# A change to a kernel

A Trainium2 kernel in Tile. Each change is traced through the code before it is run; then its result is given, and at the end why.

## The inputs

From the reference program:

~~~python
D_MODEL = 1024
BATCH = 1
SEQ = 256
DEPTH = 2
N_GROUPS = 4
GROUP_WIDTH = D_MODEL // N_GROUPS
MIX_WIDTH = N_GROUPS * GROUP_WIDTH
HEAD_DIM = 64
GROUP_HEADS = GROUP_WIDTH // HEAD_DIM
N_IN_SLICES = 10
ROPE_THETA = 10000.0
MOBA_BLOCK = 256
MOBA_TOPK = 3
MOBA_QCHUNK = 16
DILATED_CONFIGS = ((128, 1), (512, 4), (2048, 16))
GMLP_CHUNK = 128
GMLP_GROUPS = 4
CONV_WIDTH = 31
D_FF_DENSE = 2816
N_EXPERTS = 8
TOP_K = 2
D_FF_EXPERT = 3584
MOE_ROW_BLOCK = 256
N_DENSE_LAYERS = (DEPTH + 1) // 2
N_MOE_LAYERS = DEPTH // 2
NORM_EPS = 1e-6
NEG_INF = -1e30
ATTN_SCALE = HEAD_DIM ** -0.5
kernel_name = 'hybrid_moba_dilated_gmlp_conformer_moe_block'
~~~

The reference program's inputs, by name, type and shape:

~~~text
x: float32 [1, 256, 1024]
c: float32 [1, 1024]
positions: int32 [1, 256]
ada_w: float32 [2, 1024, 6144]
ada_b: float32 [2, 6144]
mix_pre_g: float32 [2, 1024]
mix_post_g: float32 [2, 1024]
ffn_pre_g: float32 [2, 1024]
ffn_post_g: float32 [2, 1024]
w_in: float32 [2, 1024, 2560]
w_out: float32 [2, 1024, 1024]
group_out_g: float32 [2, 4, 256]
gmlp_ws: float32 [2, 4, 128, 128]
gmlp_b: float32 [2, 4, 128]
conv_w: float32 [2, 31, 256]
conv_b: float32 [2, 256]
conv_ln_g: float32 [2, 256]
conv_ln_b: float32 [2, 256]
ffn_w_gate: float32 [1, 1024, 2816]
ffn_w_up: float32 [1, 1024, 2816]
ffn_w_down: float32 [1, 2816, 1024]
router_w: float32 [1, 1024, 8]
router_b: float32 [1, 8]
moe_w_gate: float32 [1, 8, 1024, 3584]
moe_w_up: float32 [1, 8, 1024, 3584]
moe_w_down: float32 [1, 8, 3584, 1024]
~~~

## The kernel

This version passes the check below. Parts that the changes do not touch are left out, as marked.

~~~python
import math
from contextlib import ExitStack, contextmanager
import numpy as _np
import concourse.bass as bass
import concourse.tile as tile
from concourse import mybir
from concourse._compat import with_exitstack
F = mybir.dt.float32
FR = mybir.dt.float32r
I32 = mybir.dt.int32
AF = mybir.ActivationFunctionType
OP = mybir.AluOpType
P = 128
D = 1024
S = 256
KC = D // P
NL = 2
EPS = 1e-6
HD = 64
NE = 8
FF = 2816
FE = 3584
CW = 31
UN = 2048
HU = UN // 2
RAW = 3
RAW2 = 6
HL = 6
NPOOL = 12
RAW1 = 1
F1 = 2
OVER = 1
AHEAD = 2
MAN = {mybir.EngineType.Pool}
BIG = 3.0e38
ADA_V = tuple((1, s) for s in range(6))
VEC = {}
_o = 0
for _n, _w in (("c", KC), ("ada_b", NL * 6 * KC), ("mix_pre", NL * KC), ("ffn_pre", NL * KC),
               ("mix_post", NL * KC), ("ffn_post", NL * KC), ("group_g", NL * KC),
               ("conv_w", NL * 2 * CW), ("conv_b", NL * 2), ("gmlp_b", NL * 4), ("router", KC * NE),
               ("freq", 32)):
    VEC[_n] = (_o, _w)
    _o += _w
NV = _o
CON, CON2 = {}, {}
for _c, _l in ((CON, (("ident", P), ("ones", P), ("upper", P), ("iota", P), ("lower", 2 * NE * NE))),
               (CON2, (("tri", P), ("maskA", S), ("maskB", S)))):
    _o = 0
    for _n, _w in _l:
        _c[_n] = (_o, _w)
        _o += _w
    _c[None] = _o
NCON, NCON2 = CON.pop(None), CON2.pop(None)
ROWS = {}
_o = 0
for _n, _w in (("ln_g", NL * S), ("ln_b", NL * S)):
    ROWS[_n] = (_o, _w)
    _o += _w
NROW = _o
def fr(ap):
    return ap.bitcast(FR)
@with_exitstack
def kernel_body(ctx: ExitStack, tc: tile.TileContext, a: dict):
    nc = tc.nc
    V, A, G, T, SY = nc.vector, nc.scalar, nc.gpsimd, nc.tensor, nc.sync
    const = ctx.enter_context(tc.tile_pool(name="const", bufs=1))
    rawp = ctx.enter_context(tc.tile_pool(name="rawp", bufs=RAW))
    hip = ctx.enter_context(tc.tile_pool(name="hip", bufs=HL))
    lop = ctx.enter_context(tc.tile_pool(name="lop", bufs=HL))
    small = ctx.enter_context(tc.tile_pool(name="small", bufs=3))
    mmp = ctx.enter_context(tc.tile_pool(name="mmp", bufs=4, space=bass.MemoryType.PSUM))
    trp = ctx.enter_context(tc.tile_pool(name="trp", bufs=2, space=bass.MemoryType.PSUM))
    accp = ctx.enter_context(tc.tile_pool(name="accp", bufs=2, space=bass.MemoryType.PSUM))
    gatep = ctx.enter_context(tc.tile_pool(name="gatep", bufs=1))
    sqp = ctx.enter_context(tc.tile_pool(name="sqp", bufs=1))
    hTp = ctx.enter_context(tc.tile_pool(name="hTp", bufs=1))
    early = ExitStack()
    pre = early.enter_context(tc.tile_pool(name="pre", bufs=1))
    rawp1 = early.enter_context(tc.tile_pool(name="rawp1", bufs=RAW1))
    con = const.tile([P, NCON], F, name="con")
    con2 = pre.tile([P, NCON2], F, name="con2")
    vec = pre.tile([P, NV], F, name="vec")
    rows = pre.tile([P, NROW], F, name="rows")
    rbias = const.tile([P, NE], F, name="rbias")
    posi = const.tile([P, 2], I32, name="posi")
    x = const.tile([P, 2, D], F, name="x")
    gw = pre.tile([P, NL, 4, P], F, name="gw")
    half_ = const.tile([P, 4], F, name="half")
    G.memset(half_, -0.5)
    def cn(n):
        o, w = CON[n] if n in CON else CON2[n]
        return (con if n in CON else con2)[:, o:o + w]
    def vc(n, i, w=KC):
        o = VEC[n][0] + i
        return vec[:, o:o + w]
    ident, ones = cn("ident"), cn("ones")
    def mm_t(name):
        return mmp.tile([P, 512], F, name=name, tag="mm")
    def tr_t(name):
        return trp.tile([P, 4, P], F, name=name, tag="tr")
    def acc_t(name):
        return accp.tile([P, 512], F, name=name, tag="acc")
    ring = {"n": 0, "pool": rawp1, "bufs": RAW1, "ready": []}
    def load(src):
        if ring["ready"]:
            return ring["ready"].pop(0)
        i = ring["n"] % (RAW + (ring["bufs"] if ring["pool"] else 0))
        ring["n"] += 1
        t = (rawp if i < RAW else ring["pool"]).tile([P, UN], F, name="raw", tag="raw")
        SY.dma_start(t, src)
        return t
    def part(raw, i):
        hi = hip.tile([P, HU], F, name="hi", tag="hi")
        lo = lop.tile([P, HU], F, name="lo", tag="lo")
        A.copy(fr(hi), raw[:, i * HU:(i + 1) * HU])
        V.tensor_sub(fr(lo), raw[:, i * HU:(i + 1) * HU], hi)
        return hi, lo
    def split(src):
        raw = load(src)
        return [part(raw, i) for i in range(2)]
    done = []
    @contextmanager
    def behind():
        with ExitStack() as s:
            for ins in done:
                s.enter_context(tc.issue_after(ins.ins))
            yield
    units = []
    ahead = {"half": 0, "raw": None, "parts": {}, "taken": 0}
    def half(n=1):
        for _ in range(n):
            u, i = divmod(ahead["half"], 2)
            if u >= len(units):
                return
            if i == 0:
                ahead["raw"] = load(units[u])
            ahead["parts"].setdefault(u, []).append(part(ahead["raw"], i))
            ahead["half"] += 1
    def take():
        u = ahead["taken"]
        ahead["taken"] += 1
        return ahead["parts"].pop(u)
    def mms(todo):
        for ps, xh, xl, w, off, n, first, last in todo:
            hi, o = w[off // HU][0], off % HU
            T.matmul(ps, fr(xh), fr(hi[:, o:o + n]), start=first, stop=False)
            T.matmul(ps, fr(xl), fr(hi[:, o:o + n]), start=False, stop=False)
        for ps, xh, xl, w, off, n, first, last in todo:
            lo, o = w[off // HU][1], off % HU
            T.matmul(ps, fr(xh), fr(lo[:, o:o + n]), start=False, stop=last)
    def rsqrt(dst, ms, k, mul, add):
        t = small.tile([P, k], F, name="nt", tag="nt")
        if isinstance(mul, float):
            ins = V.tensor_scalar(t, ms, mul, add, op0=OP.mult, op1=OP.add)
        else:
            ins = V.scalar_tensor_tensor(t, ms, add, mul, op0=OP.add, op1=OP.add)
        G.tensor_tensor(dst, t, half_[:, :k], op=OP.pow)
        return ins
    def meansq(dst, src, n, of):
        junk = sqp.tile([P, n], F, name="junk", tag="junk")
        return A.activation(junk, src, AF.Square, scale=of ** -0.5, accum_out=dst)
    sil = pre.tile([P, KC], F, name="sil")
    sil32 = pre.tile([P, KC, 32], F, name="sil32")
    sc = pre.tile([P, 2, 2, 32], F, name="sc")
    mod = const.tile([P, NL, 6, KC], F, name="mod")
    def silu_c():
        V.tensor_scalar(sil, vc("c", 0), 0.5, None, op0=OP.mult)
        th = small.tile([P, KC], F, name="cth", bufs=1)
        A.activation(th, sil, AF.Tanh)
        V.scalar_tensor_tensor(sil, th, 1.0, sil, op0=OP.add, op1=OP.mult)
        V.tensor_copy(sil32, sil[:, :, None].to_broadcast([P, KC, 32]))
    def angles():
        with tc.tile_pool(name="ang", bufs=1) as angp:
            posf = angp.tile([P, 2], F, name="posf")
            V.tensor_copy(posf, posi)
            ang = angp.tile([P, 2, 32], F, name="ang")
            for b in range(2):
                V.tensor_scalar(ang[:, b, :], vc("freq", 0, 32), posf[:, b:b + 1], None, op0=OP.mult)
            MAGIC = 12582912.0
# ... lines 181 to 183 left out
            for i, ph in enumerate((0.25, 0.0)):
                k = angp.tile([P, 2, 32], F, name=f"k{i}")
# ... lines 186 to 188 left out
                r = angp.tile([P, 2, 32], F, name=f"r{i}")
# ... lines 190 to 196 left out
    def ada_done(l, s):
        m = mod[:, l, s, :]
        V.tensor_add(m, m, vc("ada_b", (l * 6 + s) * KC))
        if s in (1, 4):
            V.scalar_tensor_tensor(m, m, 1.0, vc("mix_pre" if s == 1 else "ffn_pre", l * KC),
                                   op0=OP.add, op1=OP.mult)
        elif s in (2, 5):
            V.tensor_mul(m, m, vc("mix_post" if s == 2 else "ffn_post", l * KC))
    def ada_v(l, ss):
        for s in ss:
            for u in range(4):
                raw = load(a["ada_w"][l, s, u])
                for j in range(2):
                    k = 2 * u + j
                    junk = spare["pool"].tile([P, D], F, name="ajunk", tag="ajunk", bufs=1)
                    V.tensor_tensor_reduce(junk, raw[:, j * D:(j + 1) * D], spare["sil"], 1.0, 0.0, OP.mult, OP.add,
                                           accum_out=mod[:, l, s, k:k + 1])
                if u == 3:
                    ada_done(l, s)
                yield
    def ada_t(l, s, bank, raws=None):
        ps = bank("aps")
        for u in range(4):
            raw = raws[u] if raws else load(a["ada_w"][l, s, u])
            for j in range(2):
                for n in range(2):
                    o = 32 * (2 * j + n)
                    T.matmul(ps[o:o + 32, :], sil32[:, 2 * u + j, :], raw[:, j * D + n * 512:j * D + (n + 1) * 512],
                             start=u == 0, stop=u == 3, tile_position=(0, o))
            yield
        acc = pre.tile([P, 512], F, name="arow", tag="arow")
        A.copy(acc, ps)
        yield
        tp = tr_t("aps2")
        for k in range(4):
            T.transpose(tp[:, k, :], acc[:, k * P:(k + 1) * P], ident)
        V.tensor_reduce(mod[:, l, s, :].rearrange("p (n k) -> p n k", n=2),
                        tp.rearrange("p k (j n c) -> p n k j c", j=2, n=2)[:, :, :, :, 0],
                        axis=mybir.AxisListType.X, op=OP.add)
        ada_done(l, s)
        yield
    def in_rows(g, cols):
        for n in range(2):
            ps = tr_t("gps")
            for k in range(4):
                dg = small.tile([P, P], F, name="diag", tag="diag")
                V.tensor_scalar(dg, ident, cols[:, 4 * n + k:4 * n + k + 1], None, op0=OP.mult)
                T.matmul(ps[:, k, :], ones, dg, start=True, stop=True)
            A.copy(g[:, n * 512:(n + 1) * 512], ps.rearrange("p a b -> p (a b)"))
    def gate_rows(l, s):
        g = gatep.tile([P, D], F, name="gate", tag="gate")
        in_rows(g, mod[:, l, s, :])
        return g
    def prenorm(l, f):
        hT = [hTp.tile([P, KC, S], F, name=f"hT{i}", tag=f"hT{i}") for i in range(2)]
        xn = {}
        def scale(b):
            st = small.tile([P, 4], F, name="pst", tag="pst")
            for n in range(2):
                sq = meansq(st[:, n:n + 1], x[:, b, n * 512:(n + 1) * 512], 512, D)
            rsqrt(st[:, 2:3], st[:, 0:1], 1, st[:, 1:2], EPS)
            xn[b] = sqp.tile([P, D], F, name="xn", tag="k4", bufs=2)
            for g in range(2):
                sl = slice(g * 512, (g + 1) * 512)
                ins = V.tensor_scalar(xn[b][:, sl], x[:, b, sl], st[:, 2:3], None, op0=OP.mult)
            return ins, sq
        def turn(b):
            hf = sqp.tile([P, KC, P], F, name="hfl", tag="k4", bufs=2)
            for g in range(2):
                ps = tr_t("xps")
                for k in range(4):
                    T.transpose(ps[:, k, :], xn[b][:, (4 * g + k) * P:(4 * g + k + 1) * P], ident)
                sl = (slice(None), slice(4 * g, 4 * g + 4), slice(b * P, (b + 1) * P))
                fl = hf[:, 4 * g:4 * g + 4, :]
                for k in range(4):
                    kk = 4 * g + k
                    sc_, sh_ = mod[:, l, 3 * f + 1, kk:kk + 1], mod[:, l, 3 * f, kk:kk + 1]
                    if g:
                        A.activation(fl[:, k, :], ps[:, k, :], AF.Identity, scale=sc_, bias=sh_)
                    else:
                        V.tensor_scalar(fl[:, k, :], ps[:, k, :], sc_, sh_, op0=OP.mult, op1=OP.add)
                A.copy(fr(hT[0][sl]), fl)
                V.tensor_sub(fr(hT[1][sl]), fl, hT[0][sl])
        return hT, scale, turn
    def firstnorm(l, f, pool):
        hT, scale, _ = prenorm(l, f)
        xT = pool.tile([P, KC, S], F, name="xT0")
        def before():
            for b in range(2):
                st = small.tile([P, 4], F, name="pst", tag="pst")
                for n in range(2):
                    meansq(st[:, n:n + 1], x[:, b, n * 512:(n + 1) * 512], 512, D)
                rsqrt(st[:, 2:3], st[:, 0:1], 1, st[:, 1:2], EPS)
                xn = sqp.tile([P, D], F, name="xn", tag="k4", bufs=2)
                for g in range(2):
                    sl = slice(g * 512, (g + 1) * 512)
                    V.tensor_scalar(xn[:, sl], x[:, b, sl], st[:, 2:3], None, op0=OP.mult)
                for g in range(2):
                    ps = tr_t("xps")
                    for k in range(4):
                        T.transpose(ps[:, k, :], xn[:, (4 * g + k) * P:(4 * g + k + 1) * P], ident)
                    V.tensor_copy(xT[:, 4 * g:4 * g + 4, b * P:(b + 1) * P], ps)
        def after():
            for g in range(4):
                fl = sqp.tile([P, 2, S], F, name="fl", tag="k4", bufs=2)
                ks = slice(2 * g, 2 * g + 2)
                for k in range(2):
                    kk = 2 * g + k
                    sc_, sh_ = mod[:, l, 3 * f + 1, kk:kk + 1], mod[:, l, 3 * f, kk:kk + 1]
                    if k % 2:
                        A.activation(fl[:, k, :], xT[:, kk, :], AF.Identity, scale=sc_, bias=sh_)
                    else:
                        V.tensor_scalar(fl[:, k, :], xT[:, kk, :], sc_, sh_, op0=OP.mult, op1=OP.add)
                A.copy(fr(hT[0][:, ks, :]), fl)
                V.tensor_sub(fr(hT[1][:, ks, :]), fl, hT[0][:, ks, :])
        return hT, before, after
    def postnorm(b, y, g, out=None):
        st = small.tile([P, 4], F, name="qst", tag="qst")
        tt = sqp.tile([P, D], F, name="pnt", tag="k4", bufs=2)
        for n in range(2):
            meansq(st[:, n:n + 1], y[n], 512, D)
            sl = slice((1 - n) * 512, (2 - n) * 512)
            V.tensor_mul(tt[:, sl], y[1 - n], g[:, sl])
        rsqrt(st[:, 2:3], st[:, 0:1], 1, st[:, 1:2], EPS)
        for n in range(2):
            sl = slice(n * 512, (n + 1) * 512)
            V.scalar_tensor_tensor(x[:, b, sl], tt[:, sl], st[:, 2:3], x[:, b, sl], op0=OP.mult, op1=OP.add)
            if out is not None:
                SY.dma_start(out[:, sl], x[:, b, sl])
    def finish(last, y, g, scale, turn, fill=()):
        last(0)
        postnorm(0, y(0), g())
        done[:] = scale(0)
        last(1)
        turn(0)
        with behind():
            half()
        for fn in fill[:F1]:
            fn()
        postnorm(1, y(1), g())
        with behind():
            half()
        done[:] = scale(1)
        def rest():
            turn(1)
            for fn in fill[F1:]:
                fn()
        return rest
    def mixer(l, hT, pending, scale, turn, spare):
        with ExitStack() as s:
            mp = s.enter_context(tc.tile_pool(name=f"mx{l}", bufs=1))
            m2 = s.enter_context(tc.tile_pool(name=f"mx2{l}", bufs=2))
            mix = mp.tile([P, 2, D], F, name="mix")
            qk = mp.tile([P, 2, 4, S], F, name="qk", tag="qk")
            qkT = [qk[:, i] for i in range(2)]
            vs = mp.tile([P, 2, 512], F, name="vs")
            xp = mp.tile([P, 2, CW - 1 + S], F, name="xp")
            G.memset(xp[:, :, :CW - 1], 0.0)
            ps = {}
            at = {}
            def proj(n, b, u, w):
                if u == 0:
                    ps[n, b] = mm_t("proj")
                for j in (0, 2):
                    mms([(ps[n, b], hT[0][:, 4 * u + jj, b * P:(b + 1) * P], hT[1][:, 4 * u + jj, b * P:(b + 1) * P], w,
                          jj * 512, 512, u + jj == 0, 4 * u + jj == KC - 1) for jj in (j, j + 1)])
            def rope_a(i, b):
                t1 = m2.tile([P, 8, 2, 32], F, name="t1", tag="w5", bufs=3)
                t2 = m2.tile([P, 8, 2, 32], F, name="t2", tag="w5", bufs=3)
                for f, t in enumerate((t1, t2)):
                    V.tensor_tensor(t.rearrange("p h j i -> p (h j) i"),
                                    ps[1 + i, b].rearrange("p (g i) -> p g i", g=16),
                                    sc[:, f, b, None, :].to_broadcast([P, 16, 32]), op=OP.mult)
                r = m2.tile([P, 8, 2, 32], F, name="roped", tag="w5", bufs=3)
                for j in range(2):
                    V.tensor_tensor(r[:, :, j, :], t1[:, :, j, :], t2[:, :, 1 - j, :], op=OP.add if j else OP.subtract)
                at["rope", i, b] = r
            def rope_b(i, b):
                tp = tr_t("qkp")
                rf = at["rope", i, b].rearrange("p h j i -> p (h j i)")
                for k in range(4):
                    T.transpose(tp[:, k, :], rf[:, k * P:(k + 1) * P], ident)
                A.copy(qkT[i][:, :, b * P:(b + 1) * P], tp)
            def cin_a(b):
                tg = m2.tile([P, S], F, name="tg", tag="w2", bufs=4)
                A.activation(tg, ps[0, b][:, S:], AF.Tanh, scale=0.5)
                at["gl", b] = m2.tile([P, S], F, name="gl", tag="w2", bufs=4)
                V.scalar_tensor_tensor(at["gl", b], tg, 1.0, ps[0, b][:, :S], op0=OP.add, op1=OP.mult)
            def cin_b(b):
                tp = tr_t("glp")
                for h in range(2):
                    T.transpose(tp[:, h, :], at["gl", b][:, h * P:(h + 1) * P], ident)
                A.activation(xp[:, :, CW - 1 + b * P:CW - 1 + (b + 1) * P], tp[:, :2, :], AF.Copy, scale=0.5)
            cy = [mp.tile([P, S], F, name=f"cy{h}") for h in range(2)]
            def taps():
                cg = [mp.tile([P, S], F, name=f"cg{h}") for h in range(2)]
                for t in range(CW):
                    for h in range(2):
                        w = vec[:, VEC["conv_w"][0] + (l * 2 + h) * CW + t:][:, :1]
                        if t >= CW - NPOOL:
                            continue
                        src = xp[:, h, t:t + S]
                        if t == 0:
                            V.tensor_scalar(cy[h], src, w, vc("conv_b", l * 2 + h, 1), op0=OP.mult, op1=OP.add)
                            for tg in range(CW - NPOOL, CW):
                                wb = vec[:, VEC["conv_w"][0] + (l * 2 + h) * CW + tg:][:, :1].to_broadcast([P, S])
                                if tg == CW - NPOOL:
                                    G.tensor_tensor(cg[h], xp[:, h, tg:tg + S], wb, op=OP.mult)
                                else:
                                    p = m2.tile([P, S], F, name="cp", tag="cp")
                                    G.tensor_tensor(p, xp[:, h, tg:tg + S], wb, op=OP.mult)
                                    G.tensor_tensor(cg[h], cg[h], p, op=OP.add)
                        else:
                            V.scalar_tensor_tensor(cy[h], src, w, cy[h], op0=OP.mult, op1=OP.add)
                        yield
                for h in range(2):
                    V.tensor_add(cy[h], cy[h], cg[h])
                    yield
            def cout_a(b):
                if b == 0:
                    at["cst"] = mp.tile([P, 2, 6], F, name="cst")
                    at["cmv"] = mp.tile([P, 2, 2], F, name="cmv")
                    at["crs"] = mp.tile([P, 2], F, name="crs")
                st, mv, rs = at["cst"], at["cmv"], at["crs"]
                tp = tr_t("cvp")
                for h in range(2):
                    T.transpose(tp[:, h, :], cy[h][:, b * P:(b + 1) * P], ident)
                V.bn_stats(st[:, b, :], tp[:, :2, :].rearrange("p a b -> p (a b)"))
                V.bn_aggr(mv[:, b, :], st[:, b, :])
                rsqrt(rs[:, b:b + 1], mv[:, b, 1:2], 1, 1.0, EPS)
                z = m2.tile([P, S], F, name="cz", tag="w2", bufs=4)
                V.tensor_scalar(z, tp[:, :2, :].rearrange("p a b -> p (a b)"), mv[:, b, 0:1], rs[:, b:b + 1],
# ... lines 429 to 431 left out
                tz = m2.tile([P, S], F, name="tz", tag="w2", bufs=4)
                A.activation(tz, z, AF.Tanh)
                V.scalar_tensor_tensor(mix[:, b, 3 * S:], tz, 1.0, z, op0=OP.add, op1=OP.mult)
            def vcopy(b):
                A.copy(vs[:, b, :], ps[4, b])
            def score(i, b, hs):
                nk = (b + 1) * P
                mask = cn("maskB" if i else "maskA")[:, S - nk:]
                if hs[0] == 0:
                    at["nm", i, b] = small.tile([P, 4], F, name="nm", tag="nm")
                    at["den", i, b] = small.tile([P, 8], F, name="den", tag="den", bufs=4)
                    at["pr", i, b] = mp.tile([P, 4, nk], F, name="pr", tag=f"pr{b}")
                nm, den, pr = at["nm", i, b], at["den", i, b], at["pr", i, b]
                for h in hs:
                    sc_ = acc_t("scores")
                    lh = slice((h % 2) * HD, (h % 2) * HD + HD)
                    T.matmul(sc_[:, :nk], qkT[i][lh, h // 2, b * P:(b + 1) * P], qkT[i][lh, 2 + h // 2, :nk],
                             start=True, stop=True)
                    s_ = m2.tile([P, S], F, name="s_", tag="w2", bufs=4)
                    V.tensor_tensor_reduce(s_[:, :nk], sc_[:, :nk], mask, -0.125, BIG, OP.add, OP.min,
                                           accum_out=nm[:, h:h + 1])
                    A.activation(pr[:, h, :nk], s_[:, :nk], AF.Exp, bias=nm[:, h:h + 1], scale=-1.0,
                                 accum_out=den[:, h:h + 1])
            def probs(i, b):
                pr = at["pr", i, b]
                pt = at["pt", i, b] = m2.tile([P, 4 * (b + 1), P], F, name="pt", tag=f"pt{b}")
                for g in range(b + 1):
                    tp = tr_t("ptp")
                    for j in range(4):
                        h, kb = divmod(4 * g + j, b + 1)
                        T.transpose(tp[:, j, :], pr[:, h, kb * P:(kb + 1) * P], ident)
                    A.copy(pt[:, 4 * g:4 * g + 4, :], tp)
            def values(i, b):
                pt, den = at["pt", i, b], at["den", i, b]
                o = acc_t("o")
                for h in range(4):
                    for kb in range(b + 1):
                        T.matmul(o[:, h * HD:(h + 1) * HD], pt[:, h * (b + 1) + kb, :],
                                 vs[:, kb, i * S + h * HD:i * S + (h + 1) * HD], start=kb == 0, stop=kb == b)
                V.reciprocal(den[:, 4:], den[:, :4])
                V.tensor_mul(mix[:, b, i * S:(i + 1) * S].rearrange("p (h d) -> p h d", h=4),
                             o[:, :S].rearrange("p (h d) -> p h d", h=4),
                             den[:, 4:, None].to_broadcast([P, 4, HD]))
            def gmlp_a(b):
                if b == 0:
                    at["gst"] = mp.tile([P, 2, 6], F, name="gst")
                    at["gmv"] = mp.tile([P, 2, 2], F, name="gmv")
                    at["grs"] = mp.tile([P, 2], F, name="grs")
                    at["gel"] = mp.tile([P, 2, 512], F, name="gel")
                st, mv, rs, gel = at["gst"], at["gmv"], at["grs"], at["gel"]
                p = ps[3, b]
                sq = m2.tile([P, 512], F, name="gsq", tag="w5", bufs=3)
                A.activation(sq, p, AF.Square, scale=math.sqrt(0.044715))
                V.scalar_tensor_tensor(sq, sq, 1.0, p, op0=OP.add, op1=OP.mult)
                A.activation(sq, sq, AF.Tanh, scale=math.sqrt(2 / math.pi))
                V.scalar_tensor_tensor(gel[:, b, :], sq, 1.0, p, op0=OP.add, op1=OP.mult)
                V.bn_stats(st[:, b, :], gel[:, b, S:])
                V.bn_aggr(mv[:, b, :], st[:, b, :])
                rsqrt(rs[:, b:b + 1], mv[:, b, 1:2], 1, 1.0, 4 * EPS)
            def gmlp_b(b):
                mv, rs, gel = at["gmv"], at["grs"], at["gel"]
                vn = m2.tile([P, S], F, name="vn", tag="w2", bufs=4)
                V.tensor_scalar(vn, gel[:, b, S:], mv[:, b, 0:1], rs[:, b:b + 1], op0=OP.subtract, op1=OP.mult)
                z = acc_t("z")
                for g in range(4):
                    T.matmul(z[:, g * HD:(g + 1) * HD], gw[:, l, g, :], vn[:, g * HD:(g + 1) * HD],
                             start=True, stop=True)
                zb = m2.tile([P, S], F, name="zb", tag="w2", bufs=4)
# ... lines 500 to 504 left out
            def group_a(g, b):
                st = small.tile([P, 2], F, name="mst", tag="mst")
                m = mix[:, b, g * S:(g + 1) * S]
                meansq(st[:, 0:1], m, S, S)
                rsqrt(st[:, 1:2], st[:, 0:1], 1, 1.0, EPS)
                V.tensor_scalar(m, m, st[:, 1:2], None, op0=OP.mult)
            def group_b(g, b):
                m = mix[:, b, g * S:(g + 1) * S]
                if not mT:
                    mT[0] = mp.tile([P, KC, S], F, name="mTh", tag="qk")
                    mT[1] = mp.tile([P, KC, S], F, name="mTl")
# ... lines 516 to 518 left out
                for k in range(2):
                    kk = 2 * g + k
                    gg = vc("group_g", l * KC + kk, 1)
                    h_ = mT[0][:, kk, b * P:(b + 1) * P]
                    A.activation(fr(h_), tp[:, k, :], AF.Copy, scale=gg)
                    V.scalar_tensor_tensor(fr(mT[1][:, kk, b * P:(b + 1) * P]), tp[:, k, :], gg, h_,
                                           op0=OP.mult, op1=OP.subtract)
            acc = {}
            def out_proj(g, b, w, first, last):
                if first:
                    acc[b] = [mm_t("wo2") for _ in range(2)]
                for k in range(2):
                    sl = (slice(None), 2 * g + k, slice(b * P, (b + 1) * P))
                    mms([(acc[b][n], mT[0][sl], mT[1][sl], w, k * D + n * 512, 512, first and k == 0,
                          last and k == 1) for n in range(2)])
            conv = taps()
            def tap(n):
                for _ in range(n):
                    next(conv, None)
            gt = {}
            def gate():
                gt[0] = gate_rows(l, 2)
# ... lines 541 to 559 left out
            def slot(j):
                for fn, *args in side.get(j, []):
                    fn(*args)
                with ExitStack() as first:
                    if j < 4:
                        first.enter_context(behind())
                    for fn in spare.get(j, []):
                        fn()
                    half()
# ... lines 569 to 573 left out
            proj(0, 0, 1, w[1])
            pending()
            for u in range(2):
                slot(2 + u)
# ... lines 578 to 589 left out
            def last(b):
                if b == 0:
                    slot(24)
                out_proj(0, b, w0, False, False)
                if b == 0:
                    slot(25)
                out_proj(1, b, w1, False, True)
            return finish(last, lambda b: acc[b], lambda: gt[0], scale, turn, spare.get("fill", ()))
    def dense(l, hT, pending, scale, turn, spare):
        with ExitStack() as s:
            fp = s.enter_context(tc.tile_pool(name="ffn", bufs=1))
            f2 = spare["pool"] = s.enter_context(tc.tile_pool(name="ffn2", bufs=2))
            aT = [fp.tile([P, FF // P, S], F, name=f"aT{i}") for i in range(2)]
# ... lines 603 to 605 left out
            spare["sil"] = fp.tile([P, D], F, name="silr")
            def slot():
                j = pos["j"]
                pos["j"] += 1
                for fn, *args in later.pop(j, []):
                    fn(*args)
                with ExitStack() as first:
                    if j < 4:
                        first.enter_context(behind())
                    for fn in spare.get(j, []):
                        fn()
                    half()
            def soon(d, *fn):
                later.setdefault(pos["j"] + d, []).append(fn)
            def gu(i, n, m, u, b, w):
# ... lines 621 to 625 left out
                for j in range(0, kpu, 2):
                    mms([(p[:, :n], hT[0][:, kpu * u + jj, b * P:(b + 1) * P], hT[1][:, kpu * u + jj, b * P:(b + 1) * P],
                          w, jj * n, n, u + jj == 0, kpu * u + jj == KC - 1) for jj in (j, j + 1)])
                if u == nu - 1:
# ... lines 630 to 634 left out
            def silu(i, n, b, p):
                res[i, b] = f2.tile([P, 512], F, name="g_", tag="g_", bufs=4)
                A.activation(res[i, b][:, :n], p[:, :n], AF.Silu)
            def times(i, n, b, p):
                V.tensor_mul(res[i, b][:, :n], res[i, b][:, :n], p[:, :n])
            def turned(i, n, b):
                tp = tr_t("atp")
                for k in range(n // P):
                    T.transpose(tp[:, k, :], res[i, b][:, k * P:(k + 1) * P], ident)
                sl = (slice(None), slice(4 * i, 4 * i + n // P), slice(b * P, (b + 1) * P))
                A.copy(fr(aT[0][sl]), tp[:, :n // P, :])
                V.tensor_sub(fr(aT[1][sl]), tp[:, :n // P, :], aT[0][sl])
            for i in range(6):
                n = 512 if i < 5 else 256
                for m in range(2):
                    if i == m == 0:
# ... lines 651 to 655 left out
                        gu(i, n, m, 1, 0, w[1])
                        pending()
                        for u in range(2):
                            slot()
                            gu(i, n, m, u, 1, w[u])
                        continue
                    for u in range(n // 256):
                        w = take()
                        for b in range(2):
                            slot()
                            gu(i, n, m, u, b, w)
            acc = [[acc_t("dn") for _ in range(2)], [mm_t("dn2") for _ in range(2)]]
            nu = FF // S
            def dn(u, b, w):
                for j in range(2):
                    k = 2 * u + j
                    sl = (slice(None), k, slice(b * P, (b + 1) * P))
                    mms([(acc[b][n], aT[0][sl], aT[1][sl], w, j * D + n * 512, 512, k == 0, k == FF // P - 1)
                         for n in range(2)])
# ... lines 675 to 680 left out
            def last(b):
                for u in range(2):
                    if b == 0:
                        slot()
                    dn(nu - 2 + u, b, wl[u])
            return finish(last, lambda b: acc[b], lambda: spare["gate"], scale, turn, spare.get("fill", ()))
    lg = const.tile([P, 2, NE], F, name="lg")
    rx = const.tile([P, 2], F, name="rx")
    def router(l):
        wr = const.tile([P, KC, NE], F, name="wr")
        ws = pre.tile([P, KC, NE], F, name="ws", tag="arow")
        cs = pre.tile([P, NE], F, name="cs")
        w = vc("router", 0, KC * NE).rearrange("p (k e) -> p k e", k=KC)
        V.tensor_tensor(wr, w, mod[:, l, 4, :, None].to_broadcast([P, KC, NE]), op=OP.mult)
        V.tensor_tensor(ws, w, mod[:, l, 3, :, None].to_broadcast([P, KC, NE]), op=OP.mult)
        V.tensor_reduce(cs, ws.rearrange("p k e -> p e k"), axis=mybir.AxisListType.X, op=OP.add)
        cp = tr_t("cps").rearrange("p a b -> p (a b)")
        T.matmul(cp[:, :NE], ones, cs, start=True, stop=True)
        V.tensor_add(rbias, rbias, cp[:, :NE])
        xt = hTp.tile([P, KC, S], F, name="xt", tag="hT0")
        st = {}
        pl = {}
        def scale(b):
            st[b] = small.tile([P, 4], F, name="rst", tag="pst")
            for g in range(2):
                ps = tr_t("rps")
                for k in range(4):
                    T.transpose(ps[:, k, :], x[:, b, (4 * g + k) * P:(4 * g + k + 1) * P], ident)
                V.tensor_copy(xt[:, 4 * g:4 * g + 4, b * P:(b + 1) * P], ps)
                sq = meansq(st[b][:, g:g + 1], x[:, b, g * 512:(g + 1) * 512], 512, D)
            return rsqrt(rx[:, b:b + 1], st[b][:, 0:1], 1, st[b][:, 1:2], EPS), sq
        def turn(b):
            pl[b] = acc_t("logits")
            for k in range(KC):
                T.matmul(pl[b][:, :NE], xt[:, k, b * P:(b + 1) * P], wr[:, k, :], start=k == 0, stop=k == KC - 1)
            V.scalar_tensor_tensor(lg[:, b, :], pl[b][:, :NE], rx[:, b:b + 1], rbias, op0=OP.mult, op1=OP.add)
        return scale, turn
    def moe(l):
        with ExitStack() as s:
            ep = s.enter_context(tc.tile_pool(name="moe", bufs=1))
            e2 = s.enter_context(tc.tile_pool(name="moe2", bufs=2))
            ring.update(n=0, bufs=RAW2, pool=s.enter_context(tc.tile_pool(name="rawp2", bufs=RAW2)))
            ht = [ep.tile([P, 2, D], F, name=f"ht{i}") for i in range(2)]
            sel = ep.tile([P, 2, NE], F, name="sel")
            gat = ep.tile([P, 2, NE], F, name="gat")
            rank = ep.tile([P, 2, NE], F, name="rank")
            cnt = ep.tile([P, 1], I32, name="cnt")
            y = ep.tile([P, 2, D], F, name="y")
            G.memset(y, 0.0)
            def halves(b):
                A.activation(fr(ht[0][:, b, :]), x[:, b, :], AF.Copy, scale=rx[:, b:b + 1])
                V.scalar_tensor_tensor(fr(ht[1][:, b, :]), x[:, b, :], rx[:, b:b + 1], ht[0][:, b, :], op0=OP.mult,
                                       op1=OP.subtract)
            rp = s.enter_context(tc.tile_pool(name="route", bufs=1))
            m = rp.tile([P, 2], F, name="m")
            ge = rp.tile([P, 2, NE, NE], F, name="ge")
            gt_ = rp.tile([P, 2, NE, NE], F, name="gt")
            above = rp.tile([P, 2, NE], F, name="above")
# ... lines 739 to 788 left out
            def dispatch(e, base):
                oh = e2.tile([P, 2, P], F, name="disp", tag="disp")
                ohT = e2.tile([P, 2, P], F, name="dispT", tag="dispT")
                gs = e2.tile([P, 1], F, name="gs", tag="gs")
                xe = hTp.tile([P, 2, KC, P], F, name="xT", tag=f"hT{(e + 1) % 2}")
                def onehot():
                    for b in range(2):
                        if base:
                            io = small.tile([P, P], F, name="io", tag="diag")
                            V.tensor_scalar(io, cn("iota"), float(base), None, op0=OP.add)
                        else:
                            io = cn("iota")
                        V.tensor_scalar(fr(oh[:, b, :]), io, rank[:, b, e:e + 1], sel[:, b, e:e + 1],
                                        op0=OP.is_equal, op1=OP.mult)
                def gather(q):
# ... lines 804 to 810 left out
                    fl = sqp.tile([P, 4, P], F, name="fl", tag="k4", bufs=2)
                    for k in range(4):
# ... lines 813 to 815 left out
                        else:
                            A.activation(fl[:, k, :], tp[:, k, :], AF.Identity, scale=sc_, bias=sh_)
                    h_ = xe[:, 0, 4 * q:4 * q + 4, :]
                    A.copy(fr(h_), fl)
                    V.tensor_sub(fr(xe[:, 1, 4 * q:4 * q + 4, :]), fl, h_)
                def back():
                    tp = tr_t("ohp")
                    for b in range(2):
                        T.transpose(tp[:, b, :], oh[:, b, :], ident)
                    for b in range(2):
                        T.matmul(tp[:, 2, :1], oh[:, b, :], gat[:, b, e:e + 1], start=b == 0, stop=b == 1)
                    A.copy(fr(ohT), tp[:, :2, :])
                    V.tensor_copy(gs, tp[:, 2, :1])
                return (xe, ohT, gs), [onehot, lambda: gather(0), lambda: gather(1), back]
            def scatter(e, acc, ohT, gs, end):
                eo = [sqp.tile([P, 2, 512], F, name=f"eo{j}", tag="k4", bufs=2) for j in range(2)]
                def weigh():
                    for n in range(2):
                        A.activation(fr(eo[0][:, n, :]), acc[n], AF.Copy, scale=gs)
                        V.scalar_tensor_tensor(fr(eo[1][:, n, :]), acc[n], gs, eo[0][:, n, :], op0=OP.mult,
                                               op1=OP.subtract)
                def add(b):
                    for n in range(2):
                        sp = end[b][n] if end else tr_t("scp").rearrange("p a b -> p (a b)")
                        for j in range(2):
                            T.matmul(sp, fr(ohT[:, b, :]), fr(eo[j][:, n, :]), start=j == 0 and not end, stop=j == 1)
                        if not end:
                            yy = y[:, b, n * 512:(n + 1) * 512]
                            V.tensor_add(yy, yy, sp)
                return [weigh, lambda: add(0), lambda: add(1)]
            def experts(es, base, first=None, end=None):
                NT = FE // 512
                steps = []
                st = {"disp": {}, "acc": {}}
                def step(src, use, follow=()):
                    steps.append((src, use, list(follow)))
                def start(e):
                    st["disp"][e], todo = dispatch(e, base)
                    return todo
                def up(e, i, m, u, h):
                    def use(w):
                        xe = st["disp"][e][0]
                        if u == 0:
                            h[m] = mm_t("egu")
                        for j in (0, 2):
                            mms([(h[m], xe[:, 0, 4 * u + jj, :], xe[:, 1, 4 * u + jj, :], w, jj * 512, 512,
                                  u + jj == 0, 4 * u + jj == KC - 1) for jj in (j, j + 1)])
                    return use
                def silu(h):
                    h["act"] = e2.tile([P, 512], F, name="act", tag="act")
                    A.activation(h["act"], h[0], AF.Silu)
                def times(h):
                    V.tensor_mul(h["act"], h["act"], h[1])
                def turn(h):
                    tp = tr_t("etp")
                    for k in range(4):
                        T.transpose(tp[:, k, :], h["act"][:, k * P:(k + 1) * P], ident)
                    h["aT"] = [e2.tile([P, 4, P], F, name=f"eT{j}", tag=f"eT{j}") for j in range(2)]
                    h["tp"] = tp
                def part(h):
                    A.copy(fr(h["aT"][0]), h["tp"])
                    V.tensor_sub(fr(h["aT"][1]), h["tp"], h["aT"][0])
                def down(e, i, u, h):
                    def use(w):
                        if i == u == 0:
                            st["acc"][e] = [acc_t("eacc") for _ in range(2)]
                        aT = h["aT"]
                        for j in range(2):
                            k = 4 * i + 2 * u + j
                            mms([(st["acc"][e][n], aT[0][:, 2 * u + j, :], aT[1][:, 2 * u + j, :], w, j * D + n * 512,
                                  512, k == 0, k == FE // P - 1) for n in range(2)])
                    return use
                def spread(e):
                    for fn in scatter(e, st["acc"][e], *st["disp"][e][1:], st.get("end") if e == es[-1] else None):
                        yield fn()
                tiles = [(e, i) for e in es for i in range(NT)]
                hs = {}
                for n in range(len(tiles) + 1):
                    if n < len(tiles):
                        e, i = tiles[n]
                        h = hs[n] = {}
                        for m in range(2):
                            for u in range(2):
                                follow = []
                                if u == 1:
                                    follow = [(1, lambda h=h: silu(h))] if m == 0 else [
                                        (1, lambda h=h: times(h)), (2, lambda h=h: turn(h)), (2, lambda h=h: part(h))]
                                step(a["moe_gu"][m, e, 2 * i + u], up(e, i, m, u, h), follow)
                        if i == NT - 3 and e != es[-1]:
                            d = {}
                            s0 = steps[-4][2]
                            nx = es[es.index(e) + 1]
                            s0.append((1, lambda d=d, nx=nx: d.update(todo=start(nx))))
                            for t in range(4):
                                s0.append((2 + t, lambda d=d, t=t: d["todo"][t]()))
                    if n:
                        e, i = tiles[n - 1]
                        for u in range(2):
                            follow = []
                            if i == NT - 1 and u == 1:
                                d = {}
                                follow = [(1, lambda d=d, e=e: d.update(g=spread(e)))]
                                follow += [(t, lambda d=d: next(d["g"])) for t in (1, 2, 3)]
                            step(a["moe_dn"][e, 2 * i + u], down(e, i, u, hs[n - 1]), follow)
                if end:
                    steps[-1][2].insert(0, (0, lambda: st.update(end=end())))
                def begin():
                    if first:
                        first()
                    todo = start(es[0])
                    for fn in todo[:-1]:
                        fn()
                    steps[0][2].extend([(1, weights)] if first else [])
                    steps[0][2].append((2, todo[-1]))
                pipeline(steps, begin)
            def overflow(then):
                pool, ready = ring["pool"], []
                for m, u in ((0, 0), (0, 1), (1, 0), (1, 1), (0, 2), (0, 3)):
                    t = pool.tile([P, UN], F, name="raw", tag="raw")
                    SY.dma_start(t, a["moe_gu"][m, then, u])
                    ready.append(t)
                ring["pool"] = None
                over = nc.values_load(cnt[0:1, 0:1], min_val=0, max_val=S,
                                      skip_runtime_bounds_check_because="a count of tokens")
                with tc.If(over > P):
                    experts(list(range(NE)), P)
                ring.update(pool=pool, n=0, ready=ready)
            def sums():
                ps = [[mm_t("end") for _ in range(2)] for _ in range(2)]
                for b in range(2):
                    for n in range(2):
                        T.matmul(ps[b][n], ident, y[:, b, n * 512:(n + 1) * 512], start=True, stop=False)
                last.extend(ps)
                return ps
            last = []
            def begin():
                halves(0)
                choose()
            with tc.manual_schedule(engines=MAN):
                experts(list(range(OVER + 1)), 0, begin)
            gt = gate_rows(l, 5)
            overflow(OVER + 1)
            with tc.manual_schedule(engines=MAN):
                experts(list(range(OVER + 1, NE)), 0, end=sums)
            for b in range(2):
                postnorm(b, last[b], gt, a["out"][b * P:(b + 1) * P, :])
    order = (2, 3, 0, 1)
    units += [a["w_in"][0, n, u] for n in range(5) for u in range(2)] + [a["w_out"][0, g] for g in order]
    units += [a["ffn_gu"][m, 2 * i + u] for i in range(6) for m in range(2) for u in range(2 if i < 5 else 1)]
    units += [a["ffn_dn"][u] for u in range(FF // S)]
    units += [a["w_in"][1, n, u] for n in range(5) for u in range(2)] + [a["w_out"][1, g] for g in order]
    units.append(a["moe_gu"][0, 0, 0])
    def step(g):
        return lambda: next(g, None)
    def chain(*gs):
        for g in gs:
            yield from g
    with tc.manual_schedule(engines=MAN):
        SY.dma_start(vec, a["vec"])
        SY.dma_start(posi, a["pos"])
        silu_c()
        raws = [load(a["ada_w"][0, 1, u]) for u in range(4)]
        SY.dma_start(con, a["con"])
        for b in range(2):
            SY.dma_start(x[:, b, :], a["x"][b])
        angles()
        with tc.tile_pool(name="fnp", bufs=1) as fnp:
            hT, before, after = firstnorm(0, 0, fnp)
            ada = ada_t(0, 1, acc_t, raws)
            for _ in range(4):
                next(ada)
            before()
            next(ada)
            next(ada)
            for _ in ada_t(0, 0, acc_t):
                pass
            half(2)
            SY.dma_start(con2, a["con2"])
            SY.dma_start(gw, a["gmlp_w"])
            SY.dma_start(rows, bass.AP(tensor=a["rows"].tensor, offset=a["rows"].offset, ap=[[0, P], [1, NROW]]))
            SY.dma_start(rbias, bass.AP(tensor=a["router_b"].tensor, offset=a["router_b"].offset, ap=[[0, P], [1, NE]]))
            after()
            half(2)
        G.tensor_tensor(gw, gw, cn("tri")[:, None, None, :].to_broadcast([P, NL, 4, P]), op=OP.mult)
        ada = chain(ada_t(0, 2, mm_t), ada_t(0, 3, mm_t), ada_t(0, 4, acc_t))
        spare = {j: [step(ada)] for j in (5, 7, 9, 11, 12, 13, 14, 15, 16, 17, 18, 19, 20, 21, 22, 23, 24, 25)}
        spare[6] = [lambda: A.mul(rows, rows, 0.5)]
        nT, scale, turn = prenorm(0, 1)
        ada = ada_t(0, 5, acc_t)
        spare["fill"] = [step(ada)] * 4
        pending = mixer(0, hT, lambda: None, scale, turn, spare)
        hT, scale, turn = prenorm(1, 0)
        ada1 = ada_v(1, (0, 1, 3, 4, 2, 5))
        spare = {2 * i + 1: [step(ada if i in (6, 10) else ada1)] for i in range(33)}
        def gate():
            spare["gate"] = gate_rows(0, 5)
        spare[0] = [lambda: in_rows(spare["sil"], sil)]
        spare.setdefault(56, []).append(gate)
        nxt = []
        spare.setdefault(48, []).append(lambda: nxt.extend(router(1)))
        pending = dense(0, nT, pending, scale, turn, spare)
        scale, turn = nxt
        pending = mixer(1, hT, pending, scale, turn, {})
        pending()
    early.close()
    moe(1)
def _constants():
    i = _np.arange(P)
    c = {}
    c["ident"] = _np.eye(P)
    c["ones"] = _np.ones((P, P))
    c["upper"] = (i[:, None] < i[None, :])
    c["iota"] = _np.broadcast_to(i[None, :], (P, P))
    c["tri"] = (i[:, None] <= i[None, :])
    d = (P + i[:, None]) - _np.arange(S)[None, :]
    c["maskA"] = _np.where(d >= 0, 0.0, -8e30)
    n = (d >= 0) * ((d <= 128) * 1 + (d % 4 == 0) * 1 + (d % 16 == 0) * 1)
    c["maskB"] = _np.where(n > 0, 8 * _np.log(_np.maximum(n, 1)), -8e30)
    c["lower"] = _np.broadcast_to(_np.tile(_np.tril(_np.ones((NE, NE)), -1).reshape(-1), 2), (P, 2 * NE * NE))
    return [_np.concatenate([_np.asarray(c[n], _np.float32) for n in names], axis=1) for names in (CON, CON2)]
def _layout(inp):
    g = {k: _np.asarray(v) for k, v in inp.items()}
    col = lambda v: v.reshape(-1, P).T
    out = {}
    out["x"] = g["x"].reshape(2, P, D)
    out["pos"] = _np.ascontiguousarray(g["positions"].reshape(2, P).T)
    cw = g["conv_w"].reshape(NL, CW, 2, P).transpose(3, 0, 2, 1).reshape(P, -1)
    vec = {"c": col(g["c"]), "ada_b": col(g["ada_b"]), "mix_pre": col(g["mix_pre_g"]), "ffn_pre": col(g["ffn_pre_g"]),
           "mix_post": col(g["mix_post_g"]), "ffn_post": col(g["ffn_post_g"]), "group_g": col(g["group_out_g"]),
           "conv_w": cw, "conv_b": col(g["conv_b"]), "gmlp_b": g["gmlp_b"].reshape(NL * 4, P).T,
           "router": g["router_w"].reshape(KC, P, NE).transpose(1, 0, 2).reshape(P, -1)}
    vec["freq"] = _np.broadcast_to(_np.power(_np.float32(10000.0), -_np.arange(32, dtype=_np.float32) / _np.float32(32)),
                                   (P, 32))
    out["vec"] = _np.concatenate([vec[n] for n in VEC], axis=1)
    out["con"], out["con2"] = _constants()
    out["rows"] = _np.concatenate([g["conv_ln_g"].reshape(-1), g["conv_ln_b"].reshape(-1)])[None]
    out["router_b"] = g["router_b"].reshape(1, NE)
    out["gmlp_w"] = g["gmlp_ws"].transpose(3, 0, 1, 2)
    ada = g["ada_w"].reshape(NL, 4, 2, P, 6, D).transpose(0, 4, 1, 3, 2, 5).reshape(NL, 6, 4, P, UN)
    for l, s in ADA_V:
        w = g["ada_w"][l, :, s * D:(s + 1) * D].T.reshape(4, 2, P, D)
        ada[l, s] = w.transpose(0, 2, 1, 3).reshape(4, P, UN)
    out["ada_w"] = ada
    wi = g["w_in"].reshape(NL, D, 10, S)[:, :, [8, 9, 0, 1, 3, 4, 6, 7, 2, 5]]
    out["w_in"] = wi.reshape(NL, 2, 4, P, 5, 512).transpose(0, 4, 1, 3, 2, 5).reshape(NL, 5, 2, P, UN)
    out["w_out"] = g["w_out"].reshape(NL, 4, 2, P, D).transpose(0, 1, 3, 2, 4).reshape(NL, 4, P, UN)
    gu = []
    for n in ("ffn_w_gate", "ffn_w_up"):
        w = g[n][0]
        m = w[:, :2560].reshape(2, 4, P, 5, 512).transpose(3, 0, 2, 1, 4).reshape(10, P, UN)
        r = w[:, 2560:].reshape(KC, P, 256).transpose(1, 0, 2).reshape(1, P, UN)
        gu.append(_np.concatenate([m, r]))
    out["ffn_gu"] = _np.stack(gu)
    out["ffn_dn"] = g["ffn_w_down"][0].reshape(11, 2, P, D).transpose(0, 2, 1, 3).reshape(11, P, UN)
    gu = _np.empty((2, NE, 14, P, UN), _np.float32)
    for m, n in enumerate(("moe_w_gate", "moe_w_up")):
        gu[m].reshape(NE, 7, 2, P, 4, 512)[:] = g[n][0].reshape(NE, 2, 4, P, 7, 512).transpose(0, 4, 1, 3, 2, 5)
    out["moe_gu"] = gu
    out["moe_dn"] = g["moe_w_down"][0].reshape(NE, 14, 2, P, D).transpose(0, 1, 3, 2, 4).reshape(NE, 14, P, UN)
    return {k: _np.ascontiguousarray(v) for k, v in out.items()}
def kernel(**inputs):
    import concourse.bacc as _bacc
    import concourse.tile as _tile
    from concourse import mybir as _mybir
    from concourse.bass_utils import run_bass_kernel_spmd as _run
    nc = _bacc.Bacc("TRN2", target_bir_lowering=False, num_devices=1)
    arrays, aps = {}, {}
    for name, v in _layout(inputs).items():
        arrays[f"in_{name}_dram"] = v
        aps[name] = nc.dram_tensor(f"in_{name}_dram", v.shape, _mybir.dt.from_np(v.dtype), kind="ExternalInput").ap()
    aps["out"] = nc.dram_tensor("out_0_dram", (S, D), _mybir.dt.float32, kind="ExternalOutput").ap()
    with _tile.TileContext(nc) as tc:
        kernel_body(tc, aps)
    r = _run(nc, [arrays], core_ids=[0])
    return r.results[0]["out_0_dram"].reshape(1, S, D)
~~~

## The check

Each version is built for the chip and then run in the instruction-level simulator with its race detector on. The run must end, and the outputs must be finite and agree with the reference within bounds. A version can fail by a data race, a semaphore race, a deadlock, NaN or inf, wrong values, a read of memory that it has not written, or a refusal by the build. The simulator fills memory that was never written with NaN and refuses most reads of bytes that still belong to an earlier tile. Tile gives a tile its slot at its first write; tiles of one tag take their slots in the order in which the code first writes them, while other ready work may be reordered; a deadlock over slots is found when the kernel is built. The race detector takes semaphore waits and drains, with what follows from them, as order. Queue order serves between TensorE's matmuls and transposes, except in the row-tile case below; on another engine it does not order a compute instruction's write after an earlier compute instruction's read, whatever the distance. It also counts as data races, when nothing orders them, two engines on one PSUM bank and 32-partition quadrant, reads included; two matmuls from different row tiles of one tiling mode into one bank and quadrant; and two Pool instructions in which different Q7 cores both read or both write the same 16 partitions, the cores being counted from each operand's start partition. A wait on an engine's compute instruction covers its earlier compute instructions. Most reads of SBUF or PSUM bytes last written under another tensor's name are refused, padding included.

## Change 1, to the kernel above

~~~diff
--- before.py
+++ after.py
@@ -1009,7 +1009,7 @@
         spare = {2 * i + 1: [step(ada if i in (6, 10) else ada1)] for i in range(33)}
         def gate():
             spare["gate"] = gate_rows(0, 5)
-        spare[0] = [lambda: in_rows(spare["sil"], sil)]
+        spare[4] = [lambda: in_rows(spare["sil"], sil)]
         spare.setdefault(56, []).append(gate)
         nxt = []
         spare.setdefault(48, []).append(lambda: nxt.extend(router(1)))
~~~

### Trace

1. The diff has one hunk of one line. The entry `[lambda: in_rows(spare["sil"], sil)]` in the `spare` dict passed to `dense` moves from key 0 to key 4. The call writes the SBUF tile `silr` (`spare["sil"]`, [128, 1024] fp32, pool `ffn`, bufs 1) through two PSUM tiles of tag `tr` and eight `diag` tiles of pool `small`. No shape, tag or size changes.

2. Does key 4 collide with an existing entry? The dict is `{2 * i + 1: [...] for i in range(33)}`, so its keys are 1, 3, 5, ..., 65. Keys 56 and 48 are appended by `setdefault`, and "pool", "sil" and "gate" are strings. Key 4 is free, and nothing is overwritten. Key 0 is then absent, and `spare.get(j, [])` returns an empty list for it.

3. Who runs these entries? `dense` holds `def slot():` with `j = pos["j"]`, `pos["j"] += 1`, then `for fn in spare.get(j, []): fn()`. Slots are therefore emitted in ascending j. The initial `pos` is in the left-out lines 603 to 605, but any start at or below 1 visits 1 and 3 before 4. The original entry at key 0 shows a start at 0, since otherwise `silr` would never have been written in the passing code.

4. Which code reads `silr`? `ada_v` does: `V.tensor_tensor_reduce(junk, raw[:, j * D:(j + 1) * D], spare["sil"], 1.0, 0.0, OP.mult, OP.add, accum_out=mod[:, l, s, k:k + 1])`. `spare` there is the enclosing variable of `kernel_body`, rebound before `dense` is called. Inside `dense`, `spare["sil"] = fp.tile([P, D], F, name="silr")` puts the object in that same dict, so the lookup succeeds in Python. The tile exists as an object, without data.

5. Are slots 1 and 3 bound to that reader? The comprehension takes `ada if i in (6, 10) else ada1`. For j = 1, i = 0; for j = 3, i = 1. Both are `step(ada1)`, and `ada1 = ada_v(1, (0, 1, 3, 4, 2, 5))`. The generator is lazy, so its first `next` falls in slot 1.

6. The first trips by hand:
 - Slot 0: no spare entry; `half()` only.
 - Slot 1: s = 0, u = 0; one raw load, then two reduces with j = 0, 1, reading all 1024 columns of `silr` and writing `mod[:, 1, 0, 0:1]` and `mod[:, 1, 0, 1:2]`.
 - Slot 2: no entry.
 - Slot 3: s = 0, u = 1; two more reduces reading `silr`, into k = 2 and 3.
 - Slot 4: `in_rows(spare["sil"], sil)`, which writes `silr` by `A.copy(g[:, n * 512:(n + 1) * 512], ...)` for n = 0, 1.
 - Slot 5: s = 0, u = 2; the first read that follows a write.
 A middle trip such as slot 31 and the last at 63 come after the write (the 24 yields of `ada_v` are used up by then).

7. Could anything else write `silr` earlier? The only printed writer is the `in_rows` lambda; `silu_c` writes `sil` and `sil32`, which are different tiles. The left-out lines 603 to 605 precede the tile's creation, so they cannot write it. Lines 651 to 655 sit in the loop's first trip, and the passing code's key 0 is what supplied the value.

8. Might the scheduler move the slot-4 write ahead of the four reads? Dependencies are derived from the traced access order: the reads come first, so the later copy is a write after reads and must wait for them. Reordering of ready work therefore does not rescue the value; it pins the wrong order.

9. What bytes do the reads meet? `silr` has had no first write, so nothing has filled its bytes. The region of pool `ffn` was either never written, or was used by tiles of a closed pool such as `mx0`, whose bytes are refused under the new name. Either way four reduces read a tile nobody has written.

10. Remaining places. Slot 4 fails `j < 4`, so `in_rows` loses the `behind()` edges; those are NoSync ordering for issue only, and data order is still derived. The `tr` and `diag` uses are paired inside `in_rows`, each consumed by its matmul or copy. No space changes. These close without fault.

11. Weighing: the reads at slots 1 and 3 before the slot-4 write are certain on every schedule. NaN in `mod[:, 1, 0, 0:4]`, and later in the output, would be only a consequence; the unwritten read itself comes first. A builder complaint about a tile without a slot is possible but not shown by printed lines. The forecast is failure by a read of unwritten memory.

Verdict before the run: it reads memory that it has not written, or goes out of bounds (chance of passing: 2 in 100).

### Result

The version read memory that it had not written, or went out of bounds.

~~~text
RuntimeError: Attempt to read data for sbuf tensor silr_1593 (id: 313) accessed memory that's potentially conflicting with
  - mTl_1124 (line 515, id: 224)
  - cst_1140 (line 417, id: 225)
  - cmv_1141 (line 418, id: 226)
  - crs_1142 (line 419, 
~~~

## Trying a fix

Steps 6 and 9 found it: silr_1593 (id 313) is read before slot 4 writes it, over bytes last held by tiles of mixer: mTl_1124, cst_1140, cmv_1141, crs_1142 (ids 224 to 226 shown; the message is cut). The ada_v steps must start after slot 4.

~~~diff
--- before.py
+++ after.py
@@ -1007,5 +1007,5 @@
         hT, scale, turn = prenorm(1, 0)
         ada1 = ada_v(1, (0, 1, 3, 4, 2, 5))
-        spare = {2 * i + 1: [step(ada if i in (6, 10) else ada1)] for i in range(33)}
+        spare = {2 * i + 1: [step(ada if i in (6, 10) else ada1)] for i in range(2, 33)}
         def gate():
             spare["gate"] = gate_rows(0, 5)
~~~

The first reduce now falls in slot 5, after both copies of slot 4. From 5 to 63, 28 entries serve the 24 steps of ada_v. Shift 4 ends at slot 39, before router at 48; the last step is at slot 55, before gate at 56. The two ada steps stay at 13 and 21. Sizes are unchanged; the shifted order of raw loads and tr tiles is the small remaining risk. Chance of passing: 93 in 100.

The patched version passed the check.

The pass confirms that starting the `ada_v` steps at slot 5 is enough; the patched version was not run on a chip. The patch cures the fault and keeps the move to key 4 whole. It gives up the reduces beside slots 1 and 3, and `ada_v` now ends at slot 55 instead of 51, one slot before `gate`. No other printed place needs mending. What the try calls shift 4 is `s = 4`, the scale that `router` multiplies into `wr`; its slot 39 is right.

## Why change 1 failed

Tile takes dependencies from the traced order of accesses, so a read traced before its tile's first write gets no producer, and the later write only waits for that read. Key 0 protected these lines: it put the write before every `step(ada1)`. A chip would be harmed too (not run): columns 0 to 3 of `mod[:, 1, 0, :]` would come from leftover bytes; `ada_done` only adds the bias in place.

The trace in hindsight. Steps 5 and 6 decided it, and they hold: the generator is lazy, and its first two advances come before the write. The recount of the 24 yields agrees: with i = 6 and 10 given to `ada`, they ended at i = 25, slot 51, before the patch; in the patched version they end at i = 27, slot 55.

Step 3 left the start of `pos` to a left-out line and inferred it from key 0; the runs fit that. Step 9 left open whether the bytes were unwritten or belonged to a closed pool; the message settles the second. Step 11's NaN was offered as a consequence, but the run stopped before any value appeared, and leftover bytes need not be NaN.

To carry over. When a change moves the write of a tile between numbered slots, list every read of the tile, those inside lazy generators included, and check that the write is traced before the earliest of them; within one slot, the order in which its entries run decides.
